# MoE output combine: the last two experts accumulate into the residual rows, a pre-zeroed `yrow`, and an earlier final load and sum

A Trainium2 kernel in raw Bass, reviewed for correctness before it was run.

## The reference

~~~python
import jax, jax.numpy as jnp
from jax import lax
import numpy as np
D_MODEL = 1024
BATCH = 1
SEQ = 512
DEPTH = 1
D_MIX = D_MODEL
M_HEADS = 4
M_HEAD_DIM = 128
D_MLSTM = M_HEADS * M_HEAD_DIM
D_GMLP = D_MIX - D_MLSTM
G_GROUPS = 4
G_DIM = D_GMLP // G_GROUPS
CHUNK = 128
CONV_K = 4
N_EXPERTS = 32
TOP_K = 4
D_FF = D_MODEL
SWIGLU_LIMIT = 7.0
SWIGLU_ALPHA = 1.702
MOE_BLOCK = 128
EPS = 1e-6
PROJ_SIZES = (D_MLSTM, D_MLSTM, D_MLSTM, D_MLSTM, M_HEADS, M_HEADS, D_GMLP, D_GMLP)
D_PROJ = sum(PROJ_SIZES)
kernel_name = "hybrid_mlstm_gmlp_moe"
def rms_norm(x, gain):
    xf = x.astype(jnp.float32)
    y = xf * lax.rsqrt(jnp.mean(xf * xf, axis=-1, keepdims=True) + EPS)
    return (y * gain).astype(x.dtype)
def layer_norm(x, gain):
    xf = x.astype(jnp.float32)
    mu = jnp.mean(xf, axis=-1, keepdims=True)
    xc = xf - mu
    y = xc * lax.rsqrt(jnp.mean(xc * xc, axis=-1, keepdims=True) + EPS)
    return (y * gain).astype(x.dtype)
def causal_dwconv(x, w):
    S = x.shape[1]
    xp = jnp.pad(x, ((0, 0), (CONV_K - 1, 0), (0, 0)))
    y = xp[:, 0:S] * w[0]
    for j in range(1, CONV_K):
        y = y + xp[:, j:j + S] * w[j]
    return y
def mlstm_chunkwise(q, k, v, i_pre, f_pre):
    B, S, H, DH = q.shape
    nc = S // CHUNK
    out_dtype = q.dtype
    def chunks(t):
        return t.astype(jnp.float32).reshape(B, nc, CHUNK, H, DH).transpose(0, 3, 1, 2, 4)
    q = chunks(q)
    k = chunks(k) * (DH ** -0.5)
    v = chunks(v)
    log_i = i_pre.astype(jnp.float32).reshape(B, nc, CHUNK, H).transpose(0, 3, 1, 2)
    log_f = jax.nn.log_sigmoid(f_pre.astype(jnp.float32)).reshape(B, nc, CHUNK, H).transpose(0, 3, 1, 2)
    b = jnp.cumsum(log_f, axis=-1)
    b_last = b[..., -1]
    g = b_last[..., None] - b + log_i
    m_loc = jnp.max(g, axis=-1)
    w_loc = jnp.exp(g - m_loc[..., None])
    C_loc = jnp.einsum('bhcs,bhcsv,bhcsk->bhcvk', w_loc, v, k)
    n_loc = jnp.einsum('bhcs,bhcsk->bhck', w_loc, k)
    def step(carry, inp):
        C, n, m = carry
        Cl, nl, ml, bl = inp
        m_new = jnp.maximum(bl + m, ml)
        a = jnp.exp(bl + m - m_new)
        c = jnp.exp(ml - m_new)
        C_new = a[..., None, None] * C + c[..., None, None] * Cl
        n_new = a[..., None] * n + c[..., None] * nl
        return (C_new, n_new, m_new), (C, n, m)
    init = (jnp.zeros((B, H, DH, DH), jnp.float32),
            jnp.zeros((B, H, DH), jnp.float32),
            jnp.zeros((B, H), jnp.float32))
    xs = (jnp.moveaxis(C_loc, 2, 0), jnp.moveaxis(n_loc, 2, 0),
          jnp.moveaxis(m_loc, 2, 0), jnp.moveaxis(b_last, 2, 0))
    _, (C_prev, n_prev, m_prev) = lax.scan(step, init, xs)
    C_prev = jnp.moveaxis(C_prev, 0, 2)
    n_prev = jnp.moveaxis(n_prev, 0, 2)
    m_prev = jnp.moveaxis(m_prev, 0, 2)
    causal = jnp.tril(jnp.ones((CHUNK, CHUNK), dtype=bool))
    D = jnp.where(causal, b[..., :, None] - b[..., None, :] + log_i[..., None, :], -jnp.inf)
    a_inter = b + m_prev[..., None]
    m = jnp.maximum(a_inter, jnp.max(D, axis=-1))
    W = jnp.exp(D - m[..., None]) * jnp.einsum('bhctd,bhcsd->bhcts', q, k)
    inter = jnp.exp(a_inter - m)
    num = (jnp.einsum('bhcts,bhcsv->bhctv', W, v)
           + inter[..., None] * jnp.einsum('bhcvk,bhctk->bhctv', C_prev, q))
    den = jnp.sum(W, axis=-1) + inter * jnp.einsum('bhck,bhctk->bhct', n_prev, q)
    h = num / jnp.maximum(jnp.abs(den), jnp.exp(-m))[..., None]
    return h.transpose(0, 2, 3, 1, 4).reshape(B, S, H, DH).astype(out_dtype)
def spatial_gating(u, vg, ln_gain, w_spatial, b_spatial, out_gain):
    B, S, _ = u.shape
    nc = S // CHUNK
    u = jax.nn.gelu(u)
    vg = layer_norm(jax.nn.gelu(vg), ln_gain)
    vc = vg.reshape(B, nc, CHUNK, G_GROUPS, G_DIM)
    causal = jnp.tril(jnp.ones((CHUNK, CHUNK), dtype=bool))
    w = jnp.where(causal[None], w_spatial, 0.0)
    mixed = jnp.einsum('gts,bcsgd->bctgd', w, vc) + b_spatial.T[:, :, None]
    return rms_norm(u * mixed.reshape(B, S, D_GMLP), out_gain)
def hybrid_mixer(xn, w_in, conv_qk, b_igate, b_fgate, mlstm_norm_gain,
                 gmlp_ln_gain, w_spatial, b_spatial, gmlp_out_gain, w_out):
    B, S, _ = xn.shape
    proj = xn @ w_in
    splits = np.cumsum(PROJ_SIZES)[:-1].tolist()
    q, k, v, o, ig, fg, u, vg = jnp.split(proj, splits, axis=-1)
    qk = jax.nn.silu(causal_dwconv(jnp.concatenate([q, k], axis=-1), conv_qk))
    q, k = jnp.split(qk, 2, axis=-1)
    heads = lambda t: t.reshape(B, S, M_HEADS, M_HEAD_DIM)
    h = mlstm_chunkwise(heads(q), heads(k), heads(v), ig + b_igate, fg + b_fgate)
    h = layer_norm(h, mlstm_norm_gain)
    h_m = jax.nn.sigmoid(o) * h.reshape(B, S, D_MLSTM)
    h_g = spatial_gating(u, vg, gmlp_ln_gain, w_spatial, b_spatial, gmlp_out_gain)
    return jnp.concatenate([h_m, h_g], axis=-1) @ w_out
def moe_ffn(x, w_router, b_router, w_up, b_up, w_down, b_down):
    T, D = x.shape
    logits = (x @ w_router + b_router).astype(jnp.float32)
    top_logit, top_idx = lax.top_k(logits, TOP_K)
    gate = jax.nn.softmax(top_logit, axis=-1).astype(x.dtype)
    A = T * TOP_K
    flat_e = top_idx.reshape(A)
    flat_tok = jnp.arange(A, dtype=jnp.int32) // TOP_K
    flat_g = gate.reshape(A)
    order = jnp.argsort(flat_e)
    se, stok, sg = flat_e[order], flat_tok[order], flat_g[order]
    counts = jnp.bincount(flat_e, length=N_EXPERTS)
    padded = (counts + MOE_BLOCK - 1) // MOE_BLOCK * MOE_BLOCK
    start = jnp.cumsum(counts) - counts
    pend = jnp.cumsum(padded)
    pstart = pend - padded
    dest = pstart[se] + (jnp.arange(A) - start[se])
    n_blocks = -(-A // MOE_BLOCK) + N_EXPERTS
    nbuf = n_blocks * MOE_BLOCK
    tok_buf = jnp.zeros((nbuf,), jnp.int32).at[dest].set(stok)
    g_buf = jnp.zeros((nbuf,), x.dtype).at[dest].set(sg)
    block_e = jnp.minimum(jnp.searchsorted(pend, jnp.arange(n_blocks) * MOE_BLOCK, side='right'),
                          N_EXPERTS - 1)
    def block_fn(args):
        toks, g, e = args
        xb = x[toks]
        hb = xb @ w_up[e] + b_up[e]
        h_glu, h_lin = jnp.split(hb, 2, axis=-1)
        h_glu = jnp.minimum(h_glu, SWIGLU_LIMIT)
        h_lin = jnp.clip(h_lin, -SWIGLU_LIMIT, SWIGLU_LIMIT)
        act = h_glu * jax.nn.sigmoid(SWIGLU_ALPHA * h_glu) * (h_lin + 1.0)
        return (act @ w_down[e] + b_down[e]) * g[:, None]
    yb = lax.map(block_fn, (tok_buf.reshape(n_blocks, MOE_BLOCK),
                            g_buf.reshape(n_blocks, MOE_BLOCK), block_e))
    return jax.ops.segment_sum(yb.reshape(nbuf, D), tok_buf, num_segments=T)
def setup_inputs(seed: int = 0) -> dict:
    key = jax.random.key(seed)
    ks = jax.random.split(key, 24)
    nrm = lambda k, shape, s: jax.random.normal(k, shape, jnp.float32) * s
    L = DEPTH
    return {
        "x": nrm(ks[0], (BATCH, SEQ, D_MODEL), 1.0),
        "norm1_gain": 1.0 + nrm(ks[1], (L, D_MODEL), 0.05),
        "w_in": nrm(ks[2], (L, D_MODEL, D_PROJ), D_MODEL ** -0.5),
        "conv_qk": nrm(ks[3], (L, CONV_K, 2 * D_MLSTM), CONV_K ** -0.5),
        "b_igate": nrm(ks[4], (L, M_HEADS), 0.1),
        "b_fgate": jnp.linspace(3.0, 6.0, M_HEADS, dtype=jnp.float32)[None] + nrm(ks[5], (L, M_HEADS), 0.1),
        "mlstm_norm_gain": 1.0 + nrm(ks[6], (L, M_HEADS, M_HEAD_DIM), 0.05),
        "gmlp_ln_gain": 1.0 + nrm(ks[7], (L, D_GMLP), 0.05),
        "w_spatial": nrm(ks[8], (L, G_GROUPS, CHUNK, CHUNK), CHUNK ** -0.5),
        "b_spatial": 1.0 + nrm(ks[9], (L, G_GROUPS, CHUNK), 0.1),
        "gmlp_out_gain": 1.0 + nrm(ks[10], (L, D_GMLP), 0.05),
        "w_out": nrm(ks[11], (L, D_MIX, D_MODEL), D_MIX ** -0.5),
        "norm2_gain": 1.0 + nrm(ks[12], (L, D_MODEL), 0.05),
        "w_router": nrm(ks[13], (L, D_MODEL, N_EXPERTS), D_MODEL ** -0.5),
        "b_router": nrm(ks[14], (L, N_EXPERTS), 0.01),
        "w_up": nrm(ks[15], (L, N_EXPERTS, D_MODEL, 2 * D_FF), D_MODEL ** -0.5),
        "b_up": nrm(ks[16], (L, N_EXPERTS, 2 * D_FF), 0.02),
        "w_down": nrm(ks[17], (L, N_EXPERTS, D_FF, D_MODEL), D_FF ** -0.5),
        "b_down": nrm(ks[18], (L, N_EXPERTS, D_MODEL), 0.02),
        "final_gain": 1.0 + nrm(ks[19], (D_MODEL,), 0.05),
    }
def reference(x, norm1_gain, w_in, conv_qk, b_igate, b_fgate, mlstm_norm_gain, gmlp_ln_gain,
              w_spatial, b_spatial, gmlp_out_gain, w_out, norm2_gain, w_router, b_router,
              w_up, b_up, w_down, b_down, final_gain):
    B, S, D = x.shape
    h = x
    for l in range(DEPTH):
        xn = rms_norm(h, norm1_gain[l])
        h = h + hybrid_mixer(xn, w_in[l], conv_qk[l], b_igate[l], b_fgate[l], mlstm_norm_gain[l],
                             gmlp_ln_gain[l], w_spatial[l], b_spatial[l], gmlp_out_gain[l], w_out[l])
        hn = rms_norm(h, norm2_gain[l])
        h = h + moe_ffn(hn.reshape(B * S, D), w_router[l], b_router[l], w_up[l], b_up[l],
                        w_down[l], b_down[l]).reshape(B, S, D)
    return rms_norm(h, final_gain)
_drawn_inputs = setup_inputs
def setup_inputs(seed=0):
    import zlib
    import numpy as np
    out = dict(_drawn_inputs(seed))
    spreads = {}
    factors = {'b_igate': 64.0, 'b_up': 6.246, 'b_down': 7.218}
    for name, (base, spread) in spreads.items():
        noise = np.random.default_rng([zlib.crc32(name.encode()), seed]).standard_normal(out[name].shape)
        drawn = base * np.exp(spread * noise) if base else spread * noise
        out[name] = __import__('jax').numpy.asarray(drawn.astype(out[name].dtype))
    for name, factor in factors.items():
        out[name] = (out[name] * factor).astype(out[name].dtype)
    return out
~~~

## The kernel before

This version passed the check below.

Parts that the change does not touch are left out, as marked.

~~~python
import concourse.bass as bass
from concourse import mybir
from contextlib import ExitStack
f32 = mybir.dt.float32
f16 = mybir.dt.float16
i32 = mybir.dt.int32
u32 = mybir.dt.uint32
ALU = mybir.AluOpType
ACT = mybir.ActivationFunctionType
AXX = mybir.AxisListType.X
P = 128
T = 512
D = 1024
NT = T // P
NK = D // P
H = 4
HD = 128
DH = H * HD
NE = 32
TOPK = 4
BT = 32
NBMAX = T * TOPK // BT + NE
NROW = (T + BT) * H
YROW = (T * TOPK + BT) * H
QC = D // H
LIMIT = 7.0
ALPHA = 1.702
EPS = 1e-6
BIG = 3.0e38
def hybrid_layer(nc, x, norm1_gain, w_in, conv_qk, b_igate, b_fgate, mlstm_norm_gain, gmlp_ln_gain,
                 w_spatial, b_spatial, gmlp_out_gain, w_out, norm2_gain, w_router, b_router,
                 w_up, b_up, w_down, b_down, final_gain, out):
    ctx = ExitStack()
    with ctx:
        def sb(name, shape, dt=f32):
            return ctx.enter_context(nc.sbuf_tensor(name, shape, dt))
        def sem(name):
            return ctx.enter_context(nc.semaphore(name))
        def sems(name, n):
            return [sem(f"{name}{i}") for i in range(n)]
        hres = nc.dram_tensor("hres", (NROW, QC), f32, kind="Internal").ap()
        hsrow = nc.dram_tensor("hsrow", (NROW, QC), f32, kind="Internal").ap()
        yrow = nc.dram_tensor("yrow", (YROW, QC), f32, kind="Internal").ap()
        WSZ = 24576
        W = [sb("W0", [P, WSZ]), sb("W1", [P, WSZ])]
        UPH = NK * 2 * 512
        PIECE = 4096
# ... lines 48 to 52 left out
        n2g = sb("n2g", [P, NK])
        idx_tab = sb("idx_tab", [P, NBMAX], u32)
        gate_tab = sb("gate_tab", [P, NBMAX + 1])
        order_tab = sb("order_tab", [P, NE], i32)
        base_tab = sb("base_tab", [P, NE + 3], i32)
        idx_g = sb("idx_g", [P, 1], u32)
        idx_s = sb("idx_s", [P, 1], u32)
        half = sb("half", [P, H])
        misc = sb("misc", [P, 3624])
        off = [0]
        def m(n):
            off[0] += n
            return misc[:, off[0] - n:off[0]]
        xg, xT, ysb = m(QC), m(QC), m(QC)
        z = m(512)
        sg, aT = m(256), m(256)
# ... lines 69 to 71 left out
        bias_dn = [b[:, 512:512 + QC] for b in bias_all]
        idx_y = m(NBMAX).bitcast(u32)
        assert off[0] <= 3624
        off[0] = 0
# ... lines 76 to 87 left out
        R = W[1]
        xnT = R[:, 0:4096].rearrange("p (k t) -> p k t", k=NK)
        HT = R[:, 0:2048].rearrange("p (b k t) -> p b k t", b=2, k=NK)
        HS = R[:, 2048:4096].rearrange("p (b n) -> p b n", b=2)
        qkpre = R[:, 4096:8216].rearrange("p (f t) -> p f t", f=8)
        WT = R[:, 4096:6144].rearrange("p (c n) -> p c n", c=NT)
# ... lines 94 to 100 left out
        G = R[:, 18456:24576]
        xin = G[:, 0:4096].rearrange("p (c n) -> p c n", c=NT)
        cm = [G[0:H, 768 * i:768 * (i + 1)].rearrange("p (c t) -> p c t", c=NT) for i in range(2)]
        Q = G[:, 1536:2048]
        bT = G[0:H, 3584:4096].rearrange("p (c t) -> p c t", c=NT)
        mp = G[0:H, 4096:4101]
        Ml = G[0:H, 4104:4108]
        AT = G[:, 0:1024].rearrange("p (b n) -> p b n", b=2)
        n2row = G[:, 0:1024]
        ND = G[:, 1024:1540].rearrange("p (h d) -> p h d", h=H)
        Cst = G[:, 1540:2056].rearrange("p (h d) -> p h d", h=H)
        hnT = G[:, 2572:4620].rearrange("p (b k t) -> p b k t", b=2, k=NK)
        negM = G[0:H, 4620:5132].rearrange("p (c t) -> p c t", c=NT)
        wr = G[:, 5136:5392].rearrange("p (k n) -> p k n", k=NK)
        rb = G[:, 5392:5424]
        wg = R[:, 13336:13592].rearrange("p (k n) -> p k n", k=NK)
        gpart = R[:, 16408:16920]
        fold4 = G[:, 5424:5432]
        sel = G[0:H, 5608:6120].rearrange("p (h t) -> p h t", h=H)
        grp = [W[0][:, 4096 * i:4096 * (i + 1)].rearrange("p (k n) -> p k n", k=NK) for i in range(6)]
        VG, VGG, QG, KG, UG, OG = range(6)
        wo = W[0][:, UPH:2 * UPH].rearrange("p (k n) -> p k n", k=NK)
        S = W[0][:, 2 * UPH:3 * UPH]
        xres = S[:, 0:4096].rearrange("p (c n) -> p c n", c=NT)
        hcat = S[:, 4096:8192].rearrange("p (c n) -> p c n", c=NT)
        vsqj = G[:, 2056:2568]
        sq1k = misc[:, 0:1024]
        wsp_src = ug[:, 0, :].rearrange("p (g s) -> p g s", g=H)
        rows_src = ug[0:60, 1, 0:P]
        yfin = W[0][:, 0:16384].rearrange("p (c n) -> p c n", c=NT)
        hfin = W[0][:, 16384:20480].rearrange("p (c n) -> p c n", c=NT)
        grow, sqf, st_f = W[0][:, 20480:21504], W[0][:, 21504:22528], W[0][:, 22528:22532]
        off[0] = 8216
        def r(n):
            off[0] += n
            return R[:, off[0] - n:off[0]]
        v8 = r(32).rearrange("p (c n) -> p c n", c=NT)
# ... lines 138 to 142 left out
        OH = r(512).rearrange("p (c k e) -> p c k e", c=NT, k=TOPK)
        OHD = r(512).rearrange("p (c k e) -> p c k e", c=NT, k=TOPK)
# ... lines 145 to 181 left out
        B = [ctx.enter_context(nc.psum_tensor(f"B{i}", [P, 512], f32)) for i in range(8)]
        s_tile = sems("s_tile", NT)
        s_late_e, s_before, s_place, s_atp, s_order = (sem("s_late_e"), sem("s_before"), sem("s_place"), sem("s_atp"),
                                                       sem("s_order"))
        s_gb, s_gtab, s_small_tab, s_spread, s_g32 = (sem("s_gb"), sem("s_gtab"), sem("s_small_tab"), sem("s_spread"),
                                                      sem("s_g32"))
        s_rows, s_wg, s_small, s_late = sem("s_rows"), sem("s_wg"), sem("s_small"), sem("s_late")
        s_grp = sems("s_grp", 6)
        s_wo, s_xres = sem("s_wo"), sem("s_xres")
# ... lines 191 to 196 left out
        s_proj, s_pev = sem("s_proj"), sem("s_pev")
        s_conv, s_sig, s_qk = sem("s_conv"), sem("s_sig"), sem("s_qk")
        s_vnm, s_vsq, s_vh = sem("s_vnm"), sem("s_vsq"), sem("s_vh")
        s_wspT, s_wspe, s_wspm = sem("s_wspT"), sem("s_wspe"), sem("s_wspm")
        s_sp, s_hg, s_hsq, s_hgr = sem("s_sp"), sem("s_hg"), sem("s_hsq"), sem("s_hgr")
        s_nm, s_s, s_k = sem("s_nm"), sem("s_s"), sem("s_k")
        s_at, s_e, s_wt, s_kw = sem("s_at"), sem("s_e"), sem("s_wt"), sem("s_kw")
        s_p, s_nd = sem("s_p"), sem("s_nd")
        s_xc, s_lsq, s_hm = sem("s_xc"), sem("s_lsq"), sem("s_hm")
        s_hT, s_hTe, s_out, s_h, s_h2, s_hs = (sem("s_hT"), sem("s_hTe"), sem("s_out"), sem("s_h"), sem("s_h2"),
                                              sem("s_hs"))
        s_nT, s_nTe, s_lg, s_lge = sem("s_nT"), sem("s_nTe"), sem("s_lg"), sem("s_lge")
        s_rowst = sems("s_rowst", NT)
        s_trash = sem("s_trash")
        s_rc, s_v8, s_ex = sem("s_rc"), sem("s_v8"), sem("s_ex")
        s_mk, s_cnt, s_nbb, s_bb, s_ug, s_tabs, s_tab = (sem("s_mk"), sem("s_cnt"), sem("s_nbb"), sem("s_bb"),
                                                                sem("s_ug"), sem("s_tabs"), sem("s_tab"))
        s_w = [sems(f"s_w{par}_", 6) for par in range(2)]
        s_n2row, s_ytab = sem("s_n2row"), sem("s_ytab")
        s_bu, s_bd = sems("s_bu", 2), sems("s_bd", 2)
        s_bz, s_buc, s_bdc = sem("s_bz"), sem("s_buc"), sem("s_bdc")
        m_xg, m_xT = sem("m_xg"), sem("m_xT")
        m_u = sems("m_u", 4)
        m_z, m_gl, m_sg, m_lc, m_t, m_act, m_aT = (sem(n) for n in ("m_z", "m_gl", "m_sg", "m_lc", "m_t", "m_act",
                                                                   "m_aT"))
        m_yh = sem("m_yh")
        m_y, m_yb, m_ys, m_sc, m_is, m_ig = sem("m_y"), sem("m_yb"), sem("m_ys"), sem("m_sc"), sem("m_is"), sem("m_ig")
        f_sq, f_out, f_sum = sem("f_sq"), sem("f_out"), sem("f_sum")
        f_ready, f_y, f_r = sem("f_ready"), sem("f_y"), sem("f_r")
        s_xr, s_vr, s_hsr, s_lr, s_hr = sem("s_xr"), sem("s_vr"), sem("s_hsr"), sem("s_lr"), sem("s_hr")
        ch = {n: sem(f"chain_{n}") for n in ("dve", "pool", "act")}
        def chained(eng, name):
            n = [0]
            def link(ins):
                n[0] += 1
                ins.then_inc(ch[name], 1)
                eng.wait_ge(ch[name], n[0])
# ... lines 234 to 236 left out
        AHEAD = 2
# ... lines 238 to 251 left out
        @block.sync
        def _(sp):
            def load_x(c):
                sp.dma_start(xin[:, c, :], x[0, P * c:P * (c + 1), :]).then_inc(s_tile[c], 16)
            def load_group(slot, c0):
                sp.dma_start(grp[slot], wcols(c0)).then_inc(s_grp[slot], 16)
            load_x(0)
            load_x(1)
            load_group(VG, 1024)
            load_x(2)
            load_x(3)
            load_group(QG, 0)
            sp.wait_ge(s_const, 5)
            sp.dma_start(wg[:, :, 0:8], w_in[0, :, 2048:2056].rearrange("(k p) n -> p k n", p=P)).then_inc(s_wg, 16)
            for slot, c0 in ((KG, 512), (OG, 1536), (VGG, 2568), (UG, 2056)):
                load_group(slot, c0)
            sp.wait_ge(s_proj, 12)
            sp.dma_start(wo, w_out[0].rearrange("(k p) n -> p k n", p=P)).then_inc(s_wo, 16)
            sp.wait_ge(s_wt, NT)
            sp.dma_start(n2row, norm2_gain.broadcast_to([P, D])).then_inc(s_n2row, 16)
            sp.wait_ge(s_proj, 24)
            for c in range(NT):
                sp.dma_start(xres[:, c, :], x[0, P * c:P * (c + 1), :]).then_inc(s_xres, 16)
            def first(par, n):
                load_piece(sp, par, n, slice(par, par + 1))
            first(0, 0)
            first(0, 1)
            sp.wait_ge(s_p, NT * H)
            sp.wait_ge(s_hm, NT)
            sp.wait_ge(s_hg, NT)
            first(1, 1)
            for c in range(NT):
                if c == NT - 2:
                    sp.wait_ge(s_hTe, 2 * NT)
                    first(0, 5)
                if c == NT - 1:
                    sp.wait_ge(s_out, 2 * NT)
                    first(0, 2)
                    sp.wait_ge(s_bz, 1)
                    for par in range(2):
                        load_bias_up(sp, par, slice(par, par + 1))
                        load_bias_dn(sp, par, slice(par, par + 1))
                sp.wait_ge(s_hs, c + 1)
                rows = slice(P * H * c, P * H * (c + 1))
                sp.dma_start(hres[rows, :].rearrange("(p j) n -> p (j n)", j=H), xres[:, c, :]).then_inc(s_rowst[c], 16)
                sp.dma_start(hsrow[rows, :].rearrange("(p j) n -> p (j n)", j=H), HS[:, c % 2, :])\
                    .then_inc(s_rowst[c], 16)
            first(0, 3)
# ... lines 300 to 309 left out
            first(1, 3)
            with sp.Fori(1, NE // 2) as i:
                for par in range(2):
                    e = bass.ts(sp.value_load(order_tab[0:1, bass.ts(2 * i + par, 1)], min_val=0, max_val=NE - 1), 1)
                    done = sp.value_load(base_tab[0:1, bass.ts(2 * i + (par - 1), 1)], min_val=1, max_val=NBMAX - 1)
                    for n in range(6):
                        sp.wait_ge((*m_u, m_yh, m_y)[n], done)
                        sp.nop(nofuse=True)
                        if n == 1:
                            sp.wait_ge(m_z, done)
                            sp.nop(nofuse=True)
                            load_bias_up(sp, par, e)
                        if n == 4:
                            sp.wait_ge(m_ys, done)
                            sp.nop(nofuse=True)
                            load_bias_dn(sp, par, e)
                        if n >= AHEAD:
                            sp.wait_ge(s_w[par][n - AHEAD], 16 * i + 16)
                        load_piece(sp, par, n, e)
            done = sp.value_load(base_tab[0:1, NE - 1:NE], min_val=1, max_val=NBMAX - 1)
            sp.wait_ge(m_y, done)
            sp.nop(nofuse=True)
            sp.dma_start(grow, final_gain.rearrange("(a n) -> a n", a=1).broadcast_to([P, D]))\
                .then_inc(s_late, 16)
            for c in range(NT):
                rows = slice(P * H * c, P * H * (c + 1))
                sp.dma_start(hfin[:, c, :], hres[rows, :].rearrange("(p j) n -> p (j n)", j=H)).then_inc(s_tile[c], 16)
            sp.wait_ge(f_ready, 1)
            for c in range(NT):
                rows = slice(P * H * TOPK * c, P * H * TOPK * (c + 1))
                sp.dma_start(yfin[:, c, :], yrow[rows, :].rearrange("(p r) n -> p (r n)", r=H * TOPK))\
                    .then_inc(s_tile[c], 16)
            for c in range(NT):
                sp.wait_ge(f_y, c + 1)
                sp.dma_start(out[0, P * c:P * (c + 1), :], hfin[:, c, :]).then_inc(f_out, 16)
            sp.wait_ge(f_out, 16 * NT)
        @block.gpsimd
        def _(pool):
            link = chained(pool, "pool")
            link(pool.memset(half[:], -0.5))
            link(pool.memset(ident[:], 0.0))
            pool.affine_select(out=ident[:], in_=ident[:], compare_op=ALU.not_equal, fill=1.0, base=0,
                               pattern=[[-1, P]], channel_multiplier=1).then_inc(s_const, 1)
            pool.memset(wg, 0.0).then_inc(s_const, 1)
            link(pool.memset(tri, 1.0))
            pool.affine_select(out=tri, in_=tri, compare_op=ALU.is_ge, fill=0.0, base=0,
                               pattern=[[1, P]], channel_multiplier=-1).then_inc(s_const, 1)
            link(pool.memset(maskneg, 0.0))
            pool.affine_select(out=maskneg, in_=maskneg, compare_op=ALU.is_ge, fill=-BIG, base=0,
                               pattern=[[1, P]], channel_multiplier=-1).then_inc(s_const, 1)
            link(pool.memset(sel, 0.0))
            pool.affine_select(out=sel, in_=sel, compare_op=ALU.not_equal, fill=1.0, base=0,
                               pattern=[[-1, H], [0, P]], channel_multiplier=1).then_inc(s_const, 1)
            def rstd(col, n, done):
                link(pool.tensor_scalar(col, col, 1.0 / n, EPS, ALU.mult, ALU.add))
                pool.tensor_tensor(col, col, half[:, 0:col.shape[1]], ALU.pow).then_inc(done, 1)
            for c in range(NT):
                pool.wait_ge(s_xsq, c + 1)
                rstd(st[:, c:c + 1], D, s_xr)
            pool.wait_ge(s_wspe, 1)
            pool.affine_select(out=wspT.rearrange("p (g t) -> p g t", g=H), in_=wspT.rearrange("p (g t) -> p g t", g=H),
                               compare_op=ALU.is_ge, fill=0.0, base=0,
                               pattern=[[0, H], [1, P]], channel_multiplier=-1).then_inc(s_wspm, 1)
# ... lines 373 to 387 left out
            pool.memset(misc[:, BIAS0:BIAS0 + 2 * (512 + QC)], 0.0).then_inc(s_bz, 1)
            pool.iota(iota_i, pattern=[[1, NBMAX]], base=0, channel_multiplier=0).then_inc(s_rc, 1)
            pool.iota(tokm_i, pattern=[[TOPK * P, NT], [1, TOPK]], base=-TOPK * T, channel_multiplier=TOPK)\
                .then_inc(s_rc, 1)
            pool.iota(part_i[:, 0:1], pattern=[[0, 1]], base=0, channel_multiplier=1).then_inc(s_rc, 1)
# ... lines 393 to 395 left out
            link(pool.memset(stri, 1.0))
            link(pool.affine_select(out=stri, in_=stri, compare_op=ALU.is_gt, fill=0.0, base=0,
                                    pattern=[[1, P]], channel_multiplier=-1))
            pool.tensor_copy(stri16, stri).then_inc(s_rc, 1)
            link(pool.memset(tre, 1.0))
            pool.affine_select(out=tre, in_=tre, compare_op=ALU.is_gt, fill=0.0, base=0,
                               pattern=[[1, 36]], channel_multiplier=-1).then_inc(s_rc, 1)
            for c in range(NT):
                pool.wait_ge(s_h2, c + 1)
                rstd(st[:, 40 + c:41 + c], D, s_hr)
            pool.wait_ge(s_rc, 8)
            for buf in (hres, hsrow):
                pool.dma_start(buf[T * H:NROW, :], zrow).then_inc(s_trash, 16)
            for c in range(NT):
                pool.wait_ge(s_rowst[c], 32)
            pool.wait_ge(s_trash, 32)
            pool.wait_ge(s_tab, 1)
            total = pool.value_load(base_tab[0:1, NE:NE + 1], min_val=NE, max_val=NBMAX - 1)
            def gather(g):
                pool.tensor_copy(idx_g[:], idx_tab[:, bass.ts(g, 1)]).then_inc(m_ig, 1)
                pool.wait_ge(m_ig, g + 1)
                pool.nop(nofuse=True)
                pool.indirect_dma_start(out=xg, out_offset=None, in_=hsrow,
                                        in_offset=bass.IndirectOffsetOnAxis(ap=idx_g[:, 0:1], axis=0))\
                    .then_inc(m_xg, 16)
            def scatter(g):
                pool.tensor_copy(idx_s[:], idx_y[:, bass.ts(g, 1)]).then_inc(m_is, 1)
                pool.wait_ge(m_is, g + 1)
                pool.wait_ge(m_ys, g + 1)
                pool.nop(nofuse=True)
                pool.indirect_dma_start(out=yrow, out_offset=bass.IndirectOffsetOnAxis(ap=idx_s[:, 0:1], axis=0),
                                        in_=ysb, in_offset=None).then_inc(m_sc, 16)
            gather(0)
            pool.wait_ge(m_xT, 1)
            gather(1)
            pool.wait_ge(m_xT, 2)
            gather(2)
            pool.wait_ge(m_xT, 3)
            gather(3)
            pool.wait_ge(s_ytab, 1)
            scatter(0)
            with pool.Fori(4, total + 1) as g:
                pool.wait_ge(m_xT, g)
                pool.nop(nofuse=True)
                gather(g)
                pool.wait_ge(m_sc, 16 * (g - 3))
                pool.nop(nofuse=True)
                scatter(g - 3)
            for back in (2, 1):
                g = pool.value_load(base_tab[0:1, NE + back:NE + back + 1], min_val=NE - back, max_val=NBMAX - 1 - back)
                pool.wait_ge(m_sc, 16 * g)
                pool.nop(nofuse=True)
                scatter(g)
            pool.wait_ge(m_sc, 16 * total)
            pool.nop(nofuse=True)
            pool.wait_ge(m_xg, 16 * total + 16)
            pool.nop(nofuse=True)
            pool.memset(idx_s[:], 0).then_inc(f_ready, 1)
            for c in range(NT):
                pool.wait_ge(f_sq, c + 1)
                rstd(st_f[:, c:c + 1], D, f_r)
        @block.scalar
        def _(act):
            link = chained(act, "act")
            rows = rows_src
            for r0, n, src in ((0, 8, norm1_gain[0].rearrange("(k p) -> k p", p=P)), (8, 4, mlstm_norm_gain[0]),
                               (12, 4, gmlp_out_gain[0].rearrange("(k p) -> k p", p=P)),
                               (16, 8, norm2_gain[0].rearrange("(k p) -> k p", p=P)),
                               (24, 32, conv_qk[0].rearrange("j (f p) -> (j f) p", p=P)), (56, 4, b_spatial[0])):
                act.dma_start(rows[r0:r0 + n, :], src).then_inc(s_rows, 16)
            for c in range(NT):
                act.wait_ge(s_tile[c], 16)
                act.activation(qkT[:, 2 * c:2 * c + 2, :], xin[:, c, :].rearrange("p (a n) -> p a n", a=2), ACT.Square,
                               accum_out=st[:, c:c + 1]).then_inc(s_xsq, 1)
            act.dma_start(bg[:, 0:4], b_igate.broadcast_to([P, H])).then_inc(s_gb, 16)
            act.dma_start(bg[:, 4:8], b_fgate.broadcast_to([P, H])).then_inc(s_gb, 16)
            act.dma_start(lng, gmlp_ln_gain.broadcast_to([P, DH])).then_inc(s_small, 16)
            act.dma_start(rb, b_router.broadcast_to([P, NE])).then_inc(s_small, 16)
            act.dma_start(wr, w_router[0].rearrange("(k p) n -> p k n", p=P)).then_inc(s_late, 16)
            act.dma_start(wsp_src, w_spatial[0].rearrange("g t s -> t g s")).then_inc(s_late, 16)
            for c in range(NT):
                act.wait_ge(s_proj, 1 + c)
# ... lines 478 to 559 left out
            act.wait_ge(s_tab, 1)
            total = act.value_load(base_tab[0:1, NE:NE + 1], min_val=NE, max_val=NBMAX - 1)
            with act.Fori(0, total) as g:
                act.wait_ge(m_gl, g + 1)
                act.activation(sg, z[:, 0:256], ACT.Sigmoid, scale=ALPHA).then_inc(m_sg, 1)
            for c in range(NT):
                act.wait_ge(f_sum, c + 1)
                if c >= 1:
                    act.wait_ge(f_sq, c)
                act.activation(sqf, hfin[:, c, :], ACT.Square, accum_out=st_f[:, c:c + 1]).then_inc(f_sq, 1)
        @block.vector
        def _(dve):
            link = chained(dve, "dve")
            V = nc.vector
# ... lines 574 to 578 left out
            for c in range(NT):
# ... lines 580 to 585 left out
                for hf in range(2):
                    i = 2 * c + hf
                    dve.wait_ge(s_xT, i + 1)
                    V.tensor_tensor(xnT[:, 4 * hf:4 * hf + 4, P * c:P * (c + 1)],
                                    B[6 + hf][:].rearrange("p (k t) -> p k t", k=4),
                                    rowsT[:, 4 * hf:4 * hf + 4].unsqueeze(2).broadcast_to([P, 4, P]), ALU.mult)\
                        .then_inc(s_xTe, 1)
            V.tensor_reduce(fold4, ident[:].rearrange("p (a n) -> p n a", a=4)[:, 0:8, :], AXX, ALU.add)
# ... lines 594 to 709 left out
            def heads_norm(c):
# ... lines 711 to 717 left out
                link(V.tensor_scalar(neg, neg, -1.0 / HD, None, ALU.mult))
                V.tensor_tensor(hc, hc, neg.unsqueeze(2).broadcast_to([P, H, HD]), ALU.add).then_inc(s_xc, 1)
                dve.wait_ge(s_xc, c + 1)
            def heads_gate(c):
# ... lines 722 to 786 left out
            for c in range(NT):
# ... lines 788 to 797 left out
                if c == 0:
# ... lines 799 to 801 left out
                    V.tensor_copy(tokm, tokm_i)
                    V.tensor_copy(spread16, ident[0:BT, 0:BT].unsqueeze(1).broadcast_to([BT, H, BT]))
                    V.tensor_copy(spread, ident[0:BT, 0:BT].unsqueeze(1).broadcast_to([BT, H, BT]))
                    V.tensor_scalar(part_i[:, 1:2], part_i[:, 0:1], 5, None, ALU.logical_shift_right)
                    link(V.tensor_scalar(part_i[:, 2:3], part_i[:, 0:1], 31, None, ALU.bitwise_and))
                    link(V.tensor_copy(partf[:, 1:3], part_i[:, 1:3]))
                    link(V.tensor_scalar(partf[:, 3:4], partf[:, 1:2], float(T * TOPK * H), None, ALU.add))
                    V.tensor_scalar(partf[:, 2:3], partf[:, 2:3], float(H), None, ALU.mult)
                    link(V.tensor_copy(partf[:, 0:1], part_i[:, 0:1]))
                    V.tensor_scalar(late[:, 1:2], partf[:, 0:1], 1.5, None, ALU.is_gt)
                    link(V.tensor_scalar(expb, ones, partf[:, 0:1], None, ALU.mult))
            top_experts(NT - 1)
            V.tensor_tensor(gate, v8[:, :, 0:TOPK], v8[:, :, 0:1].broadcast_to([P, NT, TOPK]), ALU.subtract)\
                .then_inc(s_v8, 1)
            dve.wait_ge(s_cnt, 1)
# ... lines 817 to 827 left out
            link(V.tensor_copy(bbs[:, 0:NE], B[1][:, 0:NE]))
            link(V.scalar_tensor_tensor(pos, bbs[:, 0:NE].unsqueeze(1).broadcast_to([P, NT, NE]), float(BT),
                                        B[2][:, 0:128].rearrange("p (c e) -> p c e", c=NT), ALU.mult, ALU.add))
            link(V.tensor_tensor(OHD, OH, pos.unsqueeze(2).broadcast_to([P, NT, TOPK, NE]), ALU.mult))
            link(V.tensor_reduce(dest, OHD, AXX, ALU.add))
            desti = lo.bitcast(i32)
# ... lines 834 to 838 left out
            link(V.tensor_copy(lo16, desti))
            slots = iota16[:, 0:BT].unsqueeze(1).broadcast_to([P, 16, BT])
            blocks = iota16.unsqueeze(1).broadcast_to([P, 16, NBMAX])
            lo_b, hi_b = lo16.unsqueeze(2).broadcast_to([P, 16, BT]), hi16.unsqueeze(2).broadcast_to([P, 16, NBMAX])
            link(V.tensor_tensor(U16, slots, lo_b, ALU.is_equal))
            V.tensor_tensor(UT16, U16, tokm.unsqueeze(2).broadcast_to([P, NT * TOPK, BT]), ALU.mult)
            V.tensor_tensor(G16, blocks, hi_b, ALU.is_equal).then_inc(s_ug, 1)
            dve.wait_ge(s_place, 1)
# ... lines 847 to 849 left out
            dve.wait_ge(s_tabs, 1)
            V.tensor_copy(tok_s, B[3][0:BT, 0:NBMAX]).then_inc(s_small_tab, 1)
            dve.wait_ge(s_order, 1)
            V.tensor_copy(base_tab[:, 0:NE + 1], B[7][:, 0:NE + 1])
            V.tensor_scalar(base_tab[:, NE + 1:NE + 2], B[7][:, NE:NE + 1], -1.0, None, ALU.add)
            V.tensor_scalar(base_tab[:, NE + 2:NE + 3], B[7][:, NE:NE + 1], -2.0, None, ALU.add)
            link(V.tensor_copy(order_tab[:], B[7][:, 64:64 + NE]))
            dve.wait_ge(s_spread, 1)
            V.tensor_scalar(rowf, B[4][:, 0:NBMAX], 0.0, partf[:, 2:3], ALU.is_equal, ALU.mult)
            link(V.tensor_scalar(tok_i, B[4][:, 0:NBMAX], float(T * TOPK), None, ALU.add))
            link(V.tensor_scalar(tok_i, tok_i, 2, 2, ALU.logical_shift_right, ALU.logical_shift_left))
            V.scalar_tensor_tensor(idx_tab[:], tok_i, partf[:, 1:2], rowf, ALU.add, ALU.add).then_inc(s_tab, 1)
            link(V.tensor_scalar(rowf, rowf, partf[:, 3:4], None, ALU.add))
            V.scalar_tensor_tensor(idx_y, B[4][:, 0:NBMAX], float(H), rowf, ALU.mult, ALU.add).then_inc(s_ytab, 1)
            dve.wait_ge(s_ex, 1)
            link(V.tensor_reduce(gsum, gate, AXX, ALU.add))
            link(V.reciprocal(grec, gsum))
            link(V.tensor_tensor(gate, gate, grec.unsqueeze(2).broadcast_to([P, NT, TOPK]), ALU.mult))
            V.tensor_tensor(Ug.rearrange("p (c k) t -> p c k t", c=NT), U16.rearrange("p (c k) t -> p c k t", c=NT),
                            gate.unsqueeze(3).broadcast_to([P, NT, TOPK, BT]), ALU.mult).then_inc(s_ug, 1)
            dve.wait_ge(s_tabs, 2)
            V.tensor_copy(gate_s, B[7][0:BT, 0:NBMAX]).then_inc(s_small_tab, 1)
            dve.wait_ge(s_spread, 2)
            V.tensor_copy(gate_tab[:, 1:NBMAX + 1], B[6][:, 0:NBMAX]).then_inc(s_gtab, 1)
            dve.wait_ge(s_gtab, 1)
            def block_front(g, par, lead):
                glu, lin = z[:, 0:256], z[:, 256:512]
                if lead:
                    dve.wait_ge(m_aT, g)
                dve.wait_ge(m_u[3], g + 1)
                V.tensor_tensor(z, B[0][:], bias_up[par], ALU.add).then_inc(m_z, 1)
                dve.wait_ge(m_z, g + 1)
# ... lines 882 to 891 left out
            def block_out(g, par):
                dve.wait_ge(m_y, g)
                dve.wait_ge(m_is, g)
                V.tensor_tensor(ysb, B[5][:, 0:QC], bias_dn[par], ALU.add).then_inc(m_yb, 1)
                dve.wait_ge(m_yb, g + 1)
                V.tensor_scalar(ysb, ysb, gate_tab[:, bass.ts(g, 1)], None, ALU.mult).then_inc(m_ys, 1)
            def act_turn(g, lead):
                if lead:
                    dve.wait_ge(m_y, g)
                dve.wait_ge(m_act, g + 1)
                V.transpose(aT, z[:, 0:256]).then_inc(m_aT, 1)
            def x_turn(g):
                dve.wait_ge(m_xg, 16 * g + 16)
                V.transpose(xT, xg).then_inc(m_xT, 1)
            V.memset(ysb, 0.0).then_inc(m_yb, 1)
            dve.wait_ge(m_yb, 1)
            dve.wait_ge(s_tab, 1)
            x_turn(0)
            def expert(par, i, first, last):
                dve.wait_ge(s_bu[par], 16 * i + 16)
                dve.nop(nofuse=True)
                V.stream_shuffle(bias_up[par], bias_up[par], [0] * BT).then_inc(s_buc, 1)
                dve.wait_ge(s_buc, 2 * i + (par + 1))
                dve.nop(nofuse=True)
                lead = not isinstance(first, int)
                block_front(first, par, lead)
# ... lines 918 to 920 left out
                dve.wait_ge(s_bd[par], 16 * i + 16)
                dve.nop(nofuse=True)
                V.stream_shuffle(bias_dn[par], bias_dn[par], [0] * BT).then_inc(s_bdc, 1)
                dve.wait_ge(s_bdc, 2 * i + (par + 1))
                dve.nop(nofuse=True)
                with dve.If_lt(dve.to_reg(first + 1), dve.to_reg(last)):
                    with dve.Fori(first + 1, last) as g:
                        block_front(g, par, True)
                        act_turn(g, True)
                        block_out(g, par)
            def base(e):
                return dve.value_load(base_tab[0:1, bass.ts(e, 1)], min_val=1, max_val=NBMAX - 1)
            expert(0, 0, 0, base(1))
            expert(1, 0, base(1), base(2))
            with dve.Fori(1, NE // 2) as i:
                for par in range(2):
                    expert(par, i, base(2 * i + par), base(2 * i + par + 1))
            block_out(dve.value_load(base_tab[0:1, NE:NE + 1], min_val=NE, max_val=NBMAX - 1), 1)
            def sums(c):
                dve.wait_ge(s_tile[c], 48)
                part = [yfin[:, c, D * k:D * (k + 1)] for k in range(TOPK)]
                link(V.tensor_tensor(yfin[:, c, 0:2 * D], yfin[:, c, 0:2 * D], yfin[:, c, 2 * D:4 * D], ALU.add))
                link(V.tensor_tensor(part[0], part[0], part[1], ALU.add))
                V.tensor_tensor(hfin[:, c, :], hfin[:, c, :], part[0], ALU.add).then_inc(f_sum, 1)
            def final_norm(c):
                dve.wait_ge(f_r, c + 1)
                V.scalar_tensor_tensor(hfin[:, c, :], hfin[:, c, :], st_f[:, c:c + 1], grow, ALU.mult, ALU.mult)\
                    .then_inc(f_y, 1)
            sums(0)
            dve.wait_ge(s_late, 48)
            for c in range(NT):
                if c + 1 < NT:
                    sums(c + 1)
                final_norm(c)
        @block.tensor
        def _(pe):
            mm = nc.tensor.matmul
            def project(n, lhs, rhs, slot):
                pe.wait_ge(s_grp[slot], 16)
                if n >= 2:
                    pe.wait_ge(s_pev, n - 1)
                for k in range(NK):
                    ins = mm(B[n % 2][:], lhs(k), rhs(k), start=(k == 0), stop=(k == NK - 1))
                ins.then_inc(s_proj, 1)
            def tokens(n, c, slot):
                project(n, lambda k: xnT[:, k, P * c:P * (c + 1)], lambda k: grp[slot][:, k, :], slot)
            pe.wait_ge(s_const, 1)
            pe.wait_ge(s_rows, 96)
            nc.tensor.transpose(B[5][:, 0:60], rows_src, ident[0:60, 0:60]).then_inc(s_rT, 1)
            def turn_x(c):
                pe.wait_ge(s_xs, c + 1)
# ... lines 972 to 990 left out
            for f in range(8):
# ... lines 992 to 1008 left out
                if f == 6:
# ... lines 1010 to 1013 left out
                    ins.then_inc(s_tq, 1)
                    pe.wait_ge(s_late, 32)
                    for g in range(H):
                        ins = nc.tensor.transpose(B[4][:, P * g:P * (g + 1)], wsp_src[:, g, :], ident[:])
# ... lines 1018 to 1025 left out
            def chunk_products(c):
                t = slice(P * c, P * (c + 1))
                if c >= 1:
                    pe.wait_ge(s_at, c)
# ... lines 1030 to 1151 left out
            def block_up(g, par, before, loaded):
                pe.wait_ge(m_xT, g + 1)
                if before:
                    pe.wait_ge(m_z, g)
                for k in range(NK):
# ... lines 1157 to 1163 left out
                    if k % 2 == 1:
                        ins.then_inc(m_u[k // 2], 1)
            def block_down(g, par, loaded):
                pe.wait_ge(m_aT, g)
                pe.wait_ge(m_yb, g)
                for q in range(NK):
# ... lines 1170 to 1175 left out
                    if q % 4 == 3:
                        ins.then_inc(m_yh if q == 3 else m_y, 1)
            def expert(par, i, first, last):
                lead = not isinstance(first, int)
# ... lines 1180 to 1196 left out
_INS = ["x", "norm1_gain", "w_in", "conv_qk", "b_igate", "b_fgate", "mlstm_norm_gain", "gmlp_ln_gain",
        "w_spatial", "b_spatial", "gmlp_out_gain", "w_out", "norm2_gain", "w_router", "b_router",
        "w_up", "b_up", "w_down", "b_down", "final_gain"]
_OUTS = [((1, T, D), "float32")]
def kernel(**inputs):
# ... lines 1202 to 1207 left out
    for name in _INS:
        a = _np.ascontiguousarray(inputs[name])
        arrays[f"in_{name}_dram"] = a
        args.append(nc.dram_tensor(f"in_{name}_dram", a.shape, _mybir.dt.from_np(a.dtype), kind="ExternalInput").ap())
    for i, (shape, dtype) in enumerate(_OUTS):
        dt = _mybir.dt.from_np(_np.dtype(dtype))
        args.append(nc.dram_tensor(f"out_{i}_dram", shape, dt, kind="ExternalOutput").ap())
# ... lines 1215 to 1218 left out
~~~

## The change

The change shortens the tail of the kernel. Blocks of all but the last two experts are still scattered to per-(token, k) rows of `yrow`, while blocks of the last two are added straight into the residual rows `hres` by an accumulating indirect DMA. `yrow` is zeroed early from a small SBUF tile, so the slots that are never scattered count as zero. The large `yfin` load can then begin while the last expert is still running, and only the smaller `hfin` load waits for the final scatter.

~~~diff
--- before.py
+++ after.py
@@ -115,8 +115,9 @@
         rb = G[:, 5392:5424]
         wg = R[:, 13336:13592].rearrange("p (k n) -> p k n", k=NK)
         gpart = R[:, 16408:16920]
         fold4 = G[:, 5424:5432]
+        yzero = G[:, 5480:5608]
         sel = G[0:H, 5608:6120].rearrange("p (h t) -> p h t", h=H)
         grp = [W[0][:, 4096 * i:4096 * (i + 1)].rearrange("p (k n) -> p k n", k=NK) for i in range(6)]
         VG, VGG, QG, KG, UG, OG = range(6)
         wo = W[0][:, UPH:2 * UPH].rearrange("p (k n) -> p k n", k=NK)
@@ -211,8 +212,9 @@
         s_rc, s_v8, s_ex = sem("s_rc"), sem("s_v8"), sem("s_ex")
         s_mk, s_cnt, s_nbb, s_bb, s_ug, s_tabs, s_tab = (sem("s_mk"), sem("s_cnt"), sem("s_nbb"), sem("s_bb"),
                                                                 sem("s_ug"), sem("s_tabs"), sem("s_tab"))
         s_w = [sems(f"s_w{par}_", 6) for par in range(2)]
+        s_yzero, s_yclear = sem("s_yzero"), sem("s_yclear")
         s_n2row, s_ytab = sem("s_n2row"), sem("s_ytab")
         s_bu, s_bd = sems("s_bu", 2), sems("s_bd", 2)
         s_bz, s_buc, s_bdc = sem("s_bz"), sem("s_buc"), sem("s_bdc")
         m_xg, m_xT = sem("m_xg"), sem("m_xT")
@@ -266,8 +268,11 @@
             for slot, c0 in ((KG, 512), (OG, 1536), (VGG, 2568), (UG, 2056)):
                 load_group(slot, c0)
             sp.wait_ge(s_proj, 12)
             sp.dma_start(wo, w_out[0].rearrange("(k p) n -> p k n", p=P)).then_inc(s_wo, 16)
+            sp.wait_ge(s_yzero, 1)
+            sp.dma_start(yrow[0:T * TOPK * H, :].rearrange("(p r) (a n) -> p (r a) n", p=P, n=128),
+                         yzero.unsqueeze(1).broadcast_to([P, T * TOPK * H * 2 // P, 128])).then_inc(s_yclear, 16)
             sp.wait_ge(s_wt, NT)
             sp.dma_start(n2row, norm2_gain.broadcast_to([P, D])).then_inc(s_n2row, 16)
             sp.wait_ge(s_proj, 24)
             for c in range(NT):
@@ -325,21 +330,25 @@
                             load_bias_dn(sp, par, e)
                         if n >= AHEAD:
                             sp.wait_ge(s_w[par][n - AHEAD], 16 * i + 16)
                         load_piece(sp, par, n, e)
-            done = sp.value_load(base_tab[0:1, NE - 1:NE], min_val=1, max_val=NBMAX - 1)
-            sp.wait_ge(m_y, done)
+            done = sp.value_load(base_tab[0:1, NE - 1:NE], min_val=NE - 1, max_val=NBMAX - 2)
+            plain = sp.value_load(base_tab[0:1, NE - 2:NE - 1], min_val=NE - 2, max_val=NBMAX - 3)
+            sp.wait_ge(m_u[3], done)
             sp.nop(nofuse=True)
-            sp.dma_start(grow, final_gain.rearrange("(a n) -> a n", a=1).broadcast_to([P, D]))\
-                .then_inc(s_late, 16)
-            for c in range(NT):
-                rows = slice(P * H * c, P * H * (c + 1))
-                sp.dma_start(hfin[:, c, :], hres[rows, :].rearrange("(p j) n -> p (j n)", j=H)).then_inc(s_tile[c], 16)
-            sp.wait_ge(f_ready, 1)
+            sp.wait_ge(m_sc, 16 * plain)
+            sp.nop(nofuse=True)
             for c in range(NT):
                 rows = slice(P * H * TOPK * c, P * H * TOPK * (c + 1))
                 sp.dma_start(yfin[:, c, :], yrow[rows, :].rearrange("(p r) n -> p (r n)", r=H * TOPK))\
                     .then_inc(s_tile[c], 16)
+            sp.wait_ge(m_y, done)
+            sp.nop(nofuse=True)
+            sp.dma_start(grow, final_gain.rearrange("(a n) -> a n", a=1).broadcast_to([P, D])).then_inc(s_late, 16)
+            sp.wait_ge(f_ready, 1)
+            for c in range(NT):
+                rows = slice(P * H * c, P * H * (c + 1))
+                sp.dma_start(hfin[:, c, :], hres[rows, :].rearrange("(p j) n -> p (j n)", j=H)).then_inc(s_tile[c], 16)
             for c in range(NT):
                 sp.wait_ge(f_y, c + 1)
                 sp.dma_start(out[0, P * c:P * (c + 1), :], hfin[:, c, :]).then_inc(f_out, 16)
             sp.wait_ge(f_out, 16 * NT)
@@ -350,8 +359,9 @@
             link(pool.memset(ident[:], 0.0))
             pool.affine_select(out=ident[:], in_=ident[:], compare_op=ALU.not_equal, fill=1.0, base=0,
                                pattern=[[-1, P]], channel_multiplier=1).then_inc(s_const, 1)
             pool.memset(wg, 0.0).then_inc(s_const, 1)
+            pool.memset(yzero, 0.0).then_inc(s_yzero, 1)
             link(pool.memset(tri, 1.0))
             pool.affine_select(out=tri, in_=tri, compare_op=ALU.is_ge, fill=0.0, base=0,
                                pattern=[[1, P]], channel_multiplier=-1).then_inc(s_const, 1)
             link(pool.memset(maskneg, 0.0))
@@ -410,8 +420,9 @@
                 pool.wait_ge(s_rowst[c], 32)
             pool.wait_ge(s_trash, 32)
             pool.wait_ge(s_tab, 1)
             total = pool.value_load(base_tab[0:1, NE:NE + 1], min_val=NE, max_val=NBMAX - 1)
+            add_from = pool.value_load(base_tab[0:1, NE - 2:NE - 1], min_val=NE - 2, max_val=NBMAX - 3)
             def gather(g):
                 pool.tensor_copy(idx_g[:], idx_tab[:, bass.ts(g, 1)]).then_inc(m_ig, 1)
                 pool.wait_ge(m_ig, g + 1)
                 pool.nop(nofuse=True)
@@ -424,29 +435,45 @@
                 pool.wait_ge(m_ys, g + 1)
                 pool.nop(nofuse=True)
                 pool.indirect_dma_start(out=yrow, out_offset=bass.IndirectOffsetOnAxis(ap=idx_s[:, 0:1], axis=0),
                                         in_=ysb, in_offset=None).then_inc(m_sc, 16)
+            def scatter_add(g):
+                pool.tensor_copy(idx_s[:], idx_tab[:, bass.ts(g, 1)]).then_inc(m_is, 1)
+                pool.wait_ge(m_is, g + 1)
+                pool.wait_ge(m_ys, g + 1)
+                pool.nop(nofuse=True)
+                pool.indirect_dma_start(out=hres, out_offset=bass.IndirectOffsetOnAxis(ap=idx_s[:, 0:1], axis=0),
+                                        in_=ysb, in_offset=None, compute_op=ALU.add).then_inc(m_sc, 16)
             gather(0)
             pool.wait_ge(m_xT, 1)
             gather(1)
             pool.wait_ge(m_xT, 2)
             gather(2)
             pool.wait_ge(m_xT, 3)
             gather(3)
             pool.wait_ge(s_ytab, 1)
+            pool.wait_ge(s_yclear, 16)
             scatter(0)
-            with pool.Fori(4, total + 1) as g:
+            with pool.Fori(4, add_from + 3) as g:
                 pool.wait_ge(m_xT, g)
                 pool.nop(nofuse=True)
                 gather(g)
                 pool.wait_ge(m_sc, 16 * (g - 3))
                 pool.nop(nofuse=True)
                 scatter(g - 3)
+            with pool.If_lt(pool.to_reg(add_from + 2), pool.to_reg(total)):
+                with pool.Fori(add_from + 3, total + 1) as g:
+                    pool.wait_ge(m_xT, g)
+                    pool.nop(nofuse=True)
+                    gather(g)
+                    pool.wait_ge(m_sc, 16 * (g - 3))
+                    pool.nop(nofuse=True)
+                    scatter_add(g - 3)
             for back in (2, 1):
                 g = pool.value_load(base_tab[0:1, NE + back:NE + back + 1], min_val=NE - back, max_val=NBMAX - 1 - back)
                 pool.wait_ge(m_sc, 16 * g)
                 pool.nop(nofuse=True)
-                scatter(g)
+                scatter_add(g)
             pool.wait_ge(m_sc, 16 * total)
             pool.nop(nofuse=True)
             pool.wait_ge(m_xg, 16 * total + 16)
             pool.nop(nofuse=True)
@@ -936,22 +963,25 @@
                 for par in range(2):
                     expert(par, i, base(2 * i + par), base(2 * i + par + 1))
             block_out(dve.value_load(base_tab[0:1, NE:NE + 1], min_val=NE, max_val=NBMAX - 1), 1)
             def sums(c):
+                dve.wait_ge(s_tile[c], 32)
+                link(V.tensor_tensor(yfin[:, c, 0:2 * D], yfin[:, c, 0:2 * D], yfin[:, c, 2 * D:4 * D], ALU.add))
+                link(V.tensor_tensor(yfin[:, c, 0:D], yfin[:, c, 0:D], yfin[:, c, D:2 * D], ALU.add))
+            def add_residual(c):
                 dve.wait_ge(s_tile[c], 48)
-                part = [yfin[:, c, D * k:D * (k + 1)] for k in range(TOPK)]
-                link(V.tensor_tensor(yfin[:, c, 0:2 * D], yfin[:, c, 0:2 * D], yfin[:, c, 2 * D:4 * D], ALU.add))
-                link(V.tensor_tensor(part[0], part[0], part[1], ALU.add))
-                V.tensor_tensor(hfin[:, c, :], hfin[:, c, :], part[0], ALU.add).then_inc(f_sum, 1)
+                V.tensor_tensor(hfin[:, c, :], hfin[:, c, :], yfin[:, c, 0:D], ALU.add).then_inc(f_sum, 1)
             def final_norm(c):
                 dve.wait_ge(f_r, c + 1)
                 V.scalar_tensor_tensor(hfin[:, c, :], hfin[:, c, :], st_f[:, c:c + 1], grow, ALU.mult, ALU.mult)\
                     .then_inc(f_y, 1)
-            sums(0)
+            for c in range(NT):
+                sums(c)
+            add_residual(0)
             dve.wait_ge(s_late, 48)
             for c in range(NT):
                 if c + 1 < NT:
-                    sums(c + 1)
+                    add_residual(c + 1)
                 final_norm(c)
         @block.tensor
         def _(pe):
             mm = nc.tensor.matmul
~~~

## The check

The check is the build for the chip, then a run in the instruction-level simulator with its race detector on. The run must end, and the outputs must be finite and agree with the reference within bounds. The ways it can end:

A. it passes
B. a data race: two accesses to the same memory (SBUF, PSUM or DRAM) that nothing orders, a PSUM bank conflict among them
C. a semaphore race: a wait that different increments can meet, or an increment or clear that is not ordered with a wait and can change what the wait sees
D. deadlock or hang: instructions wait on each other for ever, whether the build finds the cycle, the simulator stops, or the run times out
E. NaN or inf turns up in an output or on the way
F. wrong values: finite, but they differ from the reference by more than the check allows
G. a read of memory that was never written or still holds another tile's data, or an access out of bounds
H. the build refuses the kernel: no space, an operand or instruction that the hardware rules do not allow, or a check of the builder such as low-precision accumulation
I. the chip stops the program with an error

## The review, before the run

**Block ranges.** `scatter(0)`, then `Fori(4, add_from + 3)`, covers plain scatters 0..add_from-1. The guarded loop `Fori(add_from + 3, total + 1)` covers adds add_from..total-3, and `for back in (2, 1)` covers total-2 and total-1. If the last two experts hold one block each, total = add_from+2 and the `If_lt` skips the empty loop. Gathers still number total+1, which matches `16 * total + 16`. `m_is` and `m_sc` still rise once per block. No deadlock found.

**Accumulate into `hres`.** Pool waits for `s_rowst[c]` 32 and `s_trash` 32 first. `idx_tab` gives row 4·token+quarter, or a distinct trash row per empty slot, so no index repeats inside one block. Each add waits for the previous one through `m_sc`. `hfin` is read only after `f_ready`, which follows `m_sc >= 16 * total`. Safe.

**`yrow`.** The clear covers 8192 rows: 128 partitions × 128 pieces × 128 floats. That is about 1024 descriptors per engine when spread over 16, below the limit. Pool waits `s_yclear` 16 before `scatter(0)`. SP waits `m_sc >= 16 * plain` before loading `yfin`, and only one scatter is in flight at a time. Safe.

**`yfin` over the weights.** Columns 0:16384 of `W[0]` hold the up weights. The last even-position expert has finished them when `m_u[3] >= base_tab[31]`. `hfin` and `grow` cover the down pieces and wait for `m_y >= done`. Safe.

**`yzero` lifetime.** `yzero = G[:, 5480:5608]` is `W[1]` columns 23936:24064, and `G` starts at 18456. With `PIECE = 4096`, piece 5 of `W[1]` is 20480:24576 and contains it.
- Pool writes it, and `sp.wait_ge(s_yzero, 1)` orders the DMA behind that write.
- The DMA then reads it 128 times per partition to store 8 MiB.
- The first expert of odd parity must load piece 5 over the same bytes before the expert loop.
- The only wait on `s_yclear` is Pool's, just before `scatter(0)`. SP never takes it.
- The SP lines left out are unchanged, so they cannot name the new semaphore. Pool's wait comes after routing, too late to order the first weight load in any likely arrangement.

What remains is that both DMAs may be on SP's queue. The Trainium skill, "DMA: Bandwidth & Descriptors", gives the completion semaphore as the ordering an author has and says queue order is no substitute. It does grant that, within one queue of one DMA engine, an earlier descriptor has finished reading by the time a later one completes. The chip may therefore get away with this. A detector that orders DMAs only by semaphores sees an SBUF read and an SBUF write with nothing between them. This is the place that deserves the least trust.

**`s_tile[c]`.** The counts are x 16, `yfin` 32, `hfin` 48. `sums` now waits for 32, while `hfin` can be issued after `f_ready` with `yfin` still in flight, because nothing makes SP wait for `yfin` or for the sums. Partial increments of both loads could reach 32 early. The same skill page warns about two DMAs in flight on one semaphore. The old `sums` waited only for the full 48. This is a real second suspicion, but it comes at the end of the run, long after the `yzero` overwrite.

**Other.** The `value_load` bounds fit if every expert has at least one block: total ≤ 95, so base_tab[31] ≤ 94 and base_tab[30] ≤ 93. Only the summation order changes numerically. Columns 5480:5608 show no other user in the visible lines. The `add_residual` reads are behind linked sums.

Chances: A 0.25, B 0.40, C 0.26, D 0.01, E 0.01, F 0.02, G 0.02, H 0.02, I 0.01.

Forecast: B

## The result

The version failed with a semaphore race.

~~~text
SemaphoreRace: SP (I-335) increments semaphore 100:s_tile0 from 32 to 48 and is not ordered after DVE (I-2018)'s wait for it >= 32, which can be met by SP (I-327) (incremented it to 32) and also by this update: on hardware the wait may pass after either.
~~~

## The repair

A later version passed the same check. Against the failing version:

~~~diff
--- before.py
+++ after.py
@@ -208,18 +208,19 @@
                                               sem("s_hs"))
         s_nT, s_nTe, s_lg, s_lge = sem("s_nT"), sem("s_nTe"), sem("s_lg"), sem("s_lge")
         s_rowst = sems("s_rowst", NT)
         s_trash = sem("s_trash")
         s_rc, s_v8, s_ex = sem("s_rc"), sem("s_v8"), sem("s_ex")
         s_mk, s_cnt, s_nbb, s_bb, s_ug, s_tabs, s_tab = (sem("s_mk"), sem("s_cnt"), sem("s_nbb"), sem("s_bb"),
                                                                 sem("s_ug"), sem("s_tabs"), sem("s_tab"))
         s_w = [sems(f"s_w{par}_", 6) for par in range(2)]
         s_yzero, s_yclear = sem("s_yzero"), sem("s_yclear")
+        f_rows = s_grp[0:NT]
         s_n2row, s_ytab = sem("s_n2row"), sem("s_ytab")
         s_bu, s_bd = sems("s_bu", 2), sems("s_bd", 2)
         s_bz, s_buc, s_bdc = sem("s_bz"), sem("s_buc"), sem("s_bdc")
         m_xg, m_xT = sem("m_xg"), sem("m_xT")
         m_u = sems("m_u", 4)
         m_z, m_gl, m_sg, m_lc, m_t, m_act, m_aT = (sem(n) for n in ("m_z", "m_gl", "m_sg", "m_lc", "m_t", "m_act",
                                                                    "m_aT"))
         m_yh = sem("m_yh")
         m_y, m_yb, m_ys, m_sc, m_is, m_ig = sem("m_y"), sem("m_yb"), sem("m_ys"), sem("m_sc"), sem("m_is"), sem("m_ig")
@@ -334,19 +335,19 @@
             done = sp.value_load(base_tab[0:1, NE - 1:NE], min_val=NE - 1, max_val=NBMAX - 2)
             plain = sp.value_load(base_tab[0:1, NE - 2:NE - 1], min_val=NE - 2, max_val=NBMAX - 3)
             sp.wait_ge(m_u[3], done)
             sp.nop(nofuse=True)
             sp.wait_ge(m_sc, 16 * plain)
             sp.nop(nofuse=True)
             for c in range(NT):
                 rows = slice(P * H * TOPK * c, P * H * TOPK * (c + 1))
                 sp.dma_start(yfin[:, c, :], yrow[rows, :].rearrange("(p r) n -> p (r n)", r=H * TOPK))\
-                    .then_inc(s_tile[c], 16)
+                    .then_inc(f_rows[c], 16)
             sp.wait_ge(m_y, done)
             sp.nop(nofuse=True)
             sp.dma_start(grow, final_gain.rearrange("(a n) -> a n", a=1).broadcast_to([P, D])).then_inc(s_late, 16)
             sp.wait_ge(f_ready, 1)
             for c in range(NT):
                 rows = slice(P * H * c, P * H * (c + 1))
                 sp.dma_start(hfin[:, c, :], hres[rows, :].rearrange("(p j) n -> p (j n)", j=H)).then_inc(s_tile[c], 16)
             for c in range(NT):
                 sp.wait_ge(f_y, c + 1)
@@ -958,23 +959,23 @@
             def base(e):
                 return dve.value_load(base_tab[0:1, bass.ts(e, 1)], min_val=1, max_val=NBMAX - 1)
             expert(0, 0, 0, base(1))
             expert(1, 0, base(1), base(2))
             with dve.Fori(1, NE // 2) as i:
                 for par in range(2):
                     expert(par, i, base(2 * i + par), base(2 * i + par + 1))
             block_out(dve.value_load(base_tab[0:1, NE:NE + 1], min_val=NE, max_val=NBMAX - 1), 1)
             def sums(c):
-                dve.wait_ge(s_tile[c], 32)
+                dve.wait_ge(f_rows[c], 32)
                 link(V.tensor_tensor(yfin[:, c, 0:2 * D], yfin[:, c, 0:2 * D], yfin[:, c, 2 * D:4 * D], ALU.add))
                 link(V.tensor_tensor(yfin[:, c, 0:D], yfin[:, c, 0:D], yfin[:, c, D:2 * D], ALU.add))
             def add_residual(c):
-                dve.wait_ge(s_tile[c], 48)
+                dve.wait_ge(s_tile[c], 32)
                 V.tensor_tensor(hfin[:, c, :], hfin[:, c, :], yfin[:, c, 0:D], ALU.add).then_inc(f_sum, 1)
             def final_norm(c):
                 dve.wait_ge(f_r, c + 1)
                 V.scalar_tensor_tensor(hfin[:, c, :], hfin[:, c, :], st_f[:, c:c + 1], grow, ALU.mult, ALU.mult)\
                     .then_inc(f_y, 1)
             for c in range(NT):
                 sums(c)
             add_residual(0)
             dve.wait_ge(s_late, 48)
~~~

## Which parts matter

Each of these was run through the same check:

- only the part of the repair at lines 217 to 217 (from `s_n2row, s_ytab = sem("s_n2row"), sem("s_ytab")`) of the failing version: failed with a semaphore race, as before
- only the part of the repair at lines 971 to 971 (from `dve.wait_ge(s_tile[c], 48)`) of the failing version: failed with a semaphore race, as before
- the repair without its part at lines 343 to 343 (from `.then_inc(s_tile[c], 16)`) of the failing version: deadlocked ("DeadlockException: Deadlock detected! / simulate(): machine quiescent with 17 timeline(s) still parked — deadlock: /   core 0 I-2018: parked on SemWait { wait: SyncWait { sync_type: semaphore, id: 118, ant_name: Some("s_grp0"), wait_mode: sem_ge_imm, wait_value: Some(32), wait_reg: None }, receive_overhead_ns: 7 }")
- the repair without its part at lines 967 to 967 (from `dve.wait_ge(s_tile[c], 32)`) of the failing version: passed the check
- the repair without its part at lines 971 to 971 (from `dve.wait_ge(s_tile[c], 48)`) of the failing version: deadlocked ("DeadlockException: Deadlock detected! / simulate(): machine quiescent with 16 timeline(s) still parked — deadlock: /   core 0 I-2038: parked on SemWait { wait: SyncWait { sync_type: semaphore, id: 100, ant_name: Some("s_tile0"), wait_mode: sem_ge_imm, wait_value: Some(48), wait_reg: None }, receive_overhead_ns: 7 }")

## Why

**The fault.** Three loads raise `s_tile[c]` by 16 each. `load_x(c)` takes it to 16 early in the kernel. In the failing version the `yfin` load takes it to 32, and the `hfin` load takes it to 48. Both of the last two end in `.then_inc(s_tile[c], 16)`.

The change split the old single wait in two. `sums(c)` does `dve.wait_ge(s_tile[c], 32)`, which is meant to say that `yfin` has landed. `add_residual(c)` does `dve.wait_ge(s_tile[c], 48)`.

In SP's code order, the `yfin` loads are followed by `sp.wait_ge(m_y, done)`, the `grow` load, `sp.wait_ge(f_ready, 1)` and then the `hfin` loads. None of these waits for a `yfin` load to complete or for the Vector engine to pass its wait at 32. `f_ready` comes from Pool after the last scatter. That scatter depends on the Vector engine's last `block_out`, which stands before `sums` in its code. So the `hfin` increment can arrive while the wait at 32 is still pending.

The message names `s_tile0`, so both updates belong to trip c = 0. SP (I-327) is the `yfin[:, 0, :]` load, which "incremented it to 32". SP (I-335) is the `hfin[:, 0, :]` load, which takes it from 32 to 48. DVE (I-2018) is the wait in `sums(0)`. A DMA raises its semaphore in parts as its engines finish. The value 32 can therefore be a mixture of both loads.

The older kernel put all three increments on the same semaphore, but the only wait on it shown in its tail was for 48, the full sum, which no mixture can reach early. The Scalar engine's early wait for 16 comes from the first load alone.

**The repair.** The `yfin` loads now raise `f_rows[c]`, an alias of `s_grp[0:NT]`.
- Each of those semaphores already holds 16 from its group load. Line 343 takes it to 32.
- `s_tile[c]` now ends at 16 + 16 = 32, with `hfin` as its last contributor.
- Every late threshold again equals the sum of all increments.
- The reuse looks ordered: SP passes `sp.wait_ge(s_proj, 24)`, which follows the projections' waits on `s_grp`, before it reaches line 343.

This is a cure, not a silencing: the two loads no longer share a count.

**What the partial runs decide.**
- Line 217 alone only defines a name, and the race remains. Line 971 alone leaves both loads on `s_tile[c]`, and the race remains.
- Without line 343, `sums(0)` stops at `s_grp0` >= 32. No later load raises that semaphore, so it stays at 16. Both versions that pass, the full repair and the one without line 967, move this increment.
- Without line 971, `add_residual(0)` waits for 48 on a semaphore that ends at 32, and the run deadlocks. The lower threshold follows from line 343.
- Without line 967, the check passes. `sums` then waits for `s_tile[c]` >= 32, which now means the `hfin` load. The new wait is not needed to pass. It makes the sums wait for their own data and lets them start before `hfin`.

**Not settled.** With line 967 left out, no visible Vector-engine line waits for `f_rows`, yet the detector did not object to the reads of `yfin`. The `hfin` loads come later on the same SP queue, so the detector may credit that order, but nothing shown confirms it, and the pass does not show that this wait is enough on a chip.

The repair leaves `yzero` and its clear of `yrow` untouched and passes. That part did not break this check, though the ordering that satisfies the detector is not visible.

## On a chip

It can do harm: the Trainium skill, "DMA: Bandwidth & Descriptors", reports that when two DMAs in flight share a semaphore, early completions of the later one can fill the count, and stale data was read on trn2. Here `sums` could then add `yfin` columns that still hold weights. It needs `hfin` issued while `yfin` is in flight and some DMA engines well ahead of others, and no run on a chip is shown.

## The review in hindsight

The review named the cause and chose another letter. Its `s_tile[c]` paragraph has the counts 16, 32 and 48 and the decisive remark that "nothing makes SP wait for `yfin` or for the sums". It then set this aside: "it comes at the end of the run, long after the `yzero` overwrite".

That ranking rested on "A detector that orders DMAs only by semaphores sees an SBUF read and an SBUF write with nothing between them". How the detector treats two DMAs of one SP queue was assumed. The review had itself just noted that an earlier descriptor has finished reading by the time a later one on the same queue of the same DMA engine completes, which bears on the very hazard at stake for `yzero`. The repaired version keeps `yzero` as it was and passes.

The B case thus depended on an unproved detector model and on where a piece is loaded in lines not shown. The C case needed only printed lines: two SP increments on `s_tile[c]`, a wait at the middle value, and nothing that makes SP's second increment follow that wait. The closed argument deserved the forecast over the earlier but conditional one.

## What to carry to other kernels

When a change splits one wait on a shared DMA semaphore into an early wait and a late one, list every increment of that semaphore and check whether a later load can be issued before the early wait has passed. A threshold equal to the sum of all increments cannot be met by part of them; a middle value needs the later increment ordered behind the wait, the counted loads waited for before the later one is issued, or its own semaphore for each load in flight. After moving an increment, recompute every threshold on both semaphores: here leaving either the old increment or the old 48 in place deadlocked the kernel.
